# A change to a kernel

A Trainium2 kernel in raw Bass. Each change is traced through the code before it is run; then its result is given, and at the end why.

## The inputs

From the reference program:

~~~python
D_MODEL = 1024
BATCH = 1
SEQ = 256
DEPTH = 2
GRID_W = 64
CTX_LEN = 256
EPS = 1e-6
N_MOD = 6
DN_QK_HEADS = 8
DN_V_HEADS = 16
DN_HEAD_DIM = 128
DN_REP = DN_V_HEADS // DN_QK_HEADS
DN_KEY_W = DN_QK_HEADS * DN_HEAD_DIM
DN_VAL_W = DN_V_HEADS * DN_HEAD_DIM
DN_CONV_W = 2 * DN_KEY_W + DN_VAL_W
DN_IN_W = DN_CONV_W + DN_VAL_W + 4 * DN_V_HEADS
DN_CONV = 5
DN_CHUNK = 64
ATT_Q_HEADS = 8
ATT_KV_HEADS = 2
ATT_GROUP = ATT_Q_HEADS // ATT_KV_HEADS
ATT_HEAD_DIM = 128
ATT_Q_W = ATT_Q_HEADS * ATT_HEAD_DIM
ATT_KV_W = ATT_KV_HEADS * ATT_HEAD_DIM
ATT_IN_W = ATT_Q_W + 2 * ATT_KV_W
ATT_BLOCK = 128
ROPE_THETA = 10000.0
PEER_HEADS = 8
PEER_N_KEYS = 128
PEER_N_EXPERTS = PEER_N_KEYS * PEER_N_KEYS
PEER_QUERY_DIM = 256
PEER_HALF = PEER_QUERY_DIM // 2
PEER_TOPK = 16
PEER_TOKEN_BLOCK = 128
N_DN_LAYERS = (DEPTH + 1) // 2
N_ATT_LAYERS = DEPTH // 2
N_EVEN = (DEPTH + 1) // 2
N_ODD = DEPTH // 2
A_GROUPS = 4
A_CHUNK = 128
A_WIDTH = D_MODEL // 2
B_HEADS = 8
D_FF = 2816
def setup_inputs(seed=0):
    out = dict(first_inputs(seed))
    for name, value in second_inputs(seed + 1).items():
        if name != "x":
            out[name + "_2"] = value
    return out
def setup_inputs(seed=0):
    import zlib
    import numpy as np
    out = dict(_drawn_inputs(seed))
    spreads = {}
    factors = {'norm1_g': 5.161,
     'norm2_g': 4.017,
     'dn_norm_g': 6.973,
     'att_qn_g': 8.0,
     'att_kn_g': 8.0,
     'ev_q_norm_2': 8.0,
     'ev_k_norm_2': 8.0,
     'ev_v_norm_2': 3.838,
     'od_a_re_2': 64.0,
     'od_a_im_2': 18.418,
     'od_log_dt_2': 20.508,
     'od_b_re_2': 31.416,
     'od_b_im_2': 30.04,
     'od_c_re_2': 31.424,
     'od_c_im_2': 31.088,
     'ffn_conv_b_2': 3.439}
    for name, (base, spread) in spreads.items():
        noise = np.random.default_rng([zlib.crc32(name.encode()), seed]).standard_normal(out[name].shape)
        drawn = base * np.exp(spread * noise) if base else spread * noise
        out[name] = jnp.asarray(drawn.astype(out[name].dtype))
    for name, factor in factors.items():
        out[name] = (out[name] * factor).astype(out[name].dtype)
    return out
~~~

## The kernel

This version passes the check below. Parts that the changes do not touch are left out, as marked.

~~~python
import itertools
from contextlib import ExitStack
import numpy as np
import concourse.bass as bass
import concourse.mybir as mybir
F32 = mybir.dt.float32
BF16 = mybir.dt.bfloat16
U32 = mybir.dt.uint32
ALU = mybir.AluOpType
ACT = mybir.ActivationFunctionType
AX = mybir.AxisListType.X
MUL, ADD, SUB = ALU.mult, ALU.add, ALU.subtract
# ... lines 13 to 36 left out
    off, at = {}, 0
# ... lines 38 to 46 left out
    def up(self, name=None):
        self.n += self.step
        if name is not None:
            self.values[name] = self.n
        return self.sem, self.step
    def now(self):
        return self.sem, self.n
    def at(self, name):
        return self.sem, self.values[name] if self.total else 1
# ... lines 56 to 64 left out
        self.bufs, self.landed = bufs, landed
# ... lines 66 to 89 left out
        self.banks = [psum[:, b, :] for b in range(8)]
# ... lines 91 to 98 left out
        self.arena = self.tensor("arena", self.arena_n)
# ... lines 100 to 105 left out
    def lane(self, name):
        return self.count(name, 16)
# ... lines 108 to 118 left out
    def al3(self, a, b, c):
        return self.al(a * b * c).rearrange("p (a b c) -> p a b c", a=a, b=b)
# ... lines 121 to 129 left out
class Stage:
    def __init__(self, k, name):
        self.k, self.name = k, name
        self.P, self.V, self.S, self.G = (k.count(f"{n}_{name}") for n in ("pe", "dve", "act", "pool"))
        self.before = k.stages[-1] if k.stages else None
# ... lines 135 to 155 left out
    def sp(self, e):
        pass
    def turn(self, e, out, in_):
        n = in_.shape[0]
        return e.transpose(out, in_, self.k.const("ident")[0:n, 0:n])
def load_block(k, e, key, W, k0, nk, n0, nw):
    src = W[k0 * 128:(k0 + nk) * 128, n0:n0 + nw].rearrange("(k p) n -> p k n", p=128)
    k.ring.load(e, key, lambda a: a[:, 0:nk * nw].rearrange("p (k n) -> p k n", k=nk), src)
class TokenProj:
    def __init__(self, st, name, hT, KC, W, N, ntile, done, banks=None, base=0):
        self.st, self.name, self.hT, self.KC, self.W, self.N = st, name, hT, KC, W, N
        self.ntile, self.done, self.base = ntile, done, base
        self.banks = list(range(8)) if banks is None else banks
    def cols(self):
        return [(n0, min(512, self.N - n0)) for n0 in range(0, self.N, 512)]
    def rows(self):
        return [(k0, min(4, self.KC - k0)) for k0 in range(0, self.KC, 4)]
    def bank(self, t, n0):
# ... lines 174 to 183 stand in the diff
            for k0, nk in self.rows():
                key = (self.st.name, self.name, n0, k0)
# ... lines 186 to 201 left out
class FeatureProj:
    def __init__(self, st, name, hT, KC, W, N, nt, done, banks, base=0):
        self.st, self.name, self.hT, self.KC, self.W, self.N = st, name, hT, KC, W, N
        self.nt, self.done, self.banks, self.base = nt, done, banks, base
# ... lines 206 to 209 left out
    def sp(self, e):
        for n0 in range(0, self.N, 256):
            load_block(self.st.k, e, (self.st.name, self.name, n0), self.W, 0, self.KC, self.base + n0, 256)
    def pe(self, e, between=None):
        ring, P, nb = self.st.k.ring, self.st.P, len(self.banks)
        for n0 in range(0, self.N, 256):
# ... lines 216 to 233 left out
        self.st, self.tiles, self.hT, self.A, self.B = st, tiles, hT, A, B
# ... lines 235 to 245 left out
        st, S = self.st, self.st.S
# ... lines 247 to 256 left out
        st, S = self.st, self.st.S
# ... lines 258 to 268 left out
        st, V = self.st, self.st.V
# ... lines 270 to 284 left out
        st, V = self.st, self.st.V
# ... lines 286 to 300 left out
        st = self.st
# ... lines 302 to 306 left out
        st = self.st
# ... lines 308 to 319 left out
    def __init__(self, st, name, pieces, banks=(0, 1, 2, 3)):
        self.st, self.name, self.banks = st, name, banks
        self.groups = []
        for src, dst, marks in pieces:
# ... lines 324 to 335 left out
        for g, (src, dst, m, marks) in enumerate(self.groups):
# ... lines 337 to 344 left out
        src, dst, m, marks = self.groups[g]
# ... lines 346 to 360 left out
        self.rows = k.al(128)
# ... lines 362 to 369 left out
    def sp(self, e):
        i = self.k.i
        for n, (name, l) in enumerate(VECS):
            src = i[name] if l is None else i[name][l]
            e.dma_start(self.rows[8 * n:8 * n + 8, :], src.rearrange("(k p) -> k p", p=128)).then_inc(*self.lv.up())
        e.dma_start(self.rows[88:89, :], i["dn_norm_g"]).then_inc(*self.lv.up())
        e.dma_start(self.rows[89:93, :], i["ev_b_spatial_2"][0]).then_inc(*self.lv.up("v"))
# ... lines 377 to 384 left out
    for k0 in (0, 4):
        src = k.i["ada_w"][l][k0 * 128:(k0 + 4) * 128, n * 512:(n + 1) * 512].rearrange("(k p) n -> p k n", p=128)
        ring.load(e, (key, l, n, k0), lambda a: a.rearrange("p (k n) -> p k n", k=4), src)
def pe_ada_rows(st, e, ring, key, l, n, bank, mark):
    for k0 in (0, 4):
# ... lines 390 to 400 left out
        k.gates = [k.lane(f"gates{l}_stored") for l in range(2)]
# ... lines 402 to 404 left out
        self.rows, self.bias, self.bcol = k.al(2048), k.al(128), k.al(16)
        self.lb = k.lane("ada_bias_landed")
    def sp(self, e):
        for n in range(4):
            ada_rows(self.k, e, self.ring, "ada", 0, n)
# ... lines 410 to 419 left out
        k, P, V = self.k, self.P, self.V
# ... lines 421 to 439 left out
        k, V = self.k, self.V
# ... lines 441 to 455 left out
class DeltaNet(Stage):
    def __init__(self, k):
        super().__init__(k, "dn")
        self.W = k.i["dn_w_in"][0]
        self.hT = k.al2(8, 512)
        self.qT, self.kT, self.kt = k.al2(4, 512), k.al2(4, 512), k.al3(4, 4, 128)
        self.vt = k.al3(4, 8, 128)
        self.O = k.al3(4, 8, 128)
        nl = len(LEVELS)
        self.lev = k.al(2 * nl * 16).bitcast(BF16).rearrange("p (d l m) -> p d l m", d=2, l=nl)
        self.cw = k.al2(32, 5)
        self.al_, self.be, self.g = (k.al3(4, 2, 16) for _ in range(3))
# ... lines 468 to 479 stand in the diff
        self.arows = [k.al(512) for _ in range(4)]
        self.gsum, self.crow, self.id64 = self.arows[3], self.tmp[:, 0:128], k.al(64)
        k.top = work + 6688
# ... lines 483 to 485 left out
        k.top = work
        self.bufs = {(hg, d): [k.al3(1, 4, 128)[:, 0] for _ in range(8)] for hg in range(2) for d in range(2)}
# ... lines 488 to 493 stand in the diff
                           for n, a in ((3, 0), (3, 128), (3, 256), (5, 0))] for ch, b in self.bufs.items()}
        self.blocks = {ch: b[0].rearrange("p h m -> p (h m)").rearrange("p (l h m) -> p l h m", l=4, h=4)
                       for ch, b in self.bufs.items()}
# ... lines 497 to 500 left out
        self.st = k.al2(4, 8)
# ... lines 502 to 505 left out
        self.z = [TokenProj(self, f"z{h}", self.hT, 8, self.W, 1024, 4,
                            lambda t, n0, h=h: self.S.at(("z", h, t, n0)), base=4096 + h * 1024) for h in range(2)]
        self.l_lev, self.l_cw, self.l_alog = k.lane("lev_landed"), k.lane("dnconv_landed"), k.lane("alog_landed")
# ... lines 509 to 514 stand in the diff
        return self.k.banks[j % 3 if j < 12 else j % 4]
    def jobs(self, half):
        return [("q", half * 4 + n, n) for n in range(4)] + [("k", 8 + half * 4 + n, n) for n in range(4)] + \
               [("v", 16 + half * 8 + n, n) for n in range(8)]
    def sp(self, e):
        for k0 in (0, 4):
            load_block(self.k, e, ("dn", "gates", k0), self.W, k0, 4, 6144, 64)
        for half in range(2):
            jobs = self.jobs(half)
            for j in range(0, 16, 2):
                load_block(self.k, e, ("dn", "in", half, j), self.W, 0, 8, jobs[j][1] * 128, 256)
                if half == 0 and j == 0:
# ... lines 527 to 539 stand in the diff
    def pool_bias(self, e, half, m):
        for j, (l, n) in enumerate(self.LATE[half][4 * m:4 * m + 4]):
            e.dma_start(self.gb[m % 2][32 * j:32 * j + 2, :], self.k.i["ada_b"][l][512 * n:512 * n + 512].partition_broadcast(2),
                        ).then_inc(*self.l_gb[m % 2].up(("b", half, m)))
    def pool_store(self, e, half, m):
        e.wait_ge(*self.V.at(("fin", half, m)))
        for j, (l, n) in enumerate(self.LATE[half][4 * m:4 * m + 4]):
            e.dma_start(self.k.vecs_d[l, n // 2][:, n % 2 * 512:n % 2 * 512 + 512], self.gb[m % 2][32 * j:32 * j + 2, :],
                        ).then_inc(*self.k.gates[l].up(("m", m)))
        self.k.gates[half].mark("all")
    def pool_late(self, e, half):
        k, G = self.k, self.G
# ... lines 552 to 574 left out
        k, i, G = self.k, self.k.i, self.G
# ... lines 576 to 586 left out
        for half in range(2):
# ... lines 588 to 597 left out
    def pe(self, e):
        k, P, ring = self.k, self.P, self.k.ring
# ... lines 600 to 608 left out
        for k0 in (0, 4):
            e.wait_ge(*ring.ready(("dn", "gates", k0)))
            ws.append(ring.buf(("dn", "gates", k0))[:, 0:256].rearrange("p (k n) -> p k n", k=4) if ring.slot else None)
        for q in range(4):
            for a in range(2):
                m = e.matmul(k.banks[4][64 * a:64 * a + 64, :], ws[a][:, q, :], self.hT[:, 4 * a + q, :], start=q == 0, stop=q == 3,
                             tile_position=(0, 64 * a))
        m.then_inc(*P.up("gp"))
        for k0 in (0, 4):
            ring.free(("dn", "gates", k0), P)
        for half in range(2):
            if half:
                self.meet(e, P, "half")
            for j, (kind, c, n) in enumerate(self.jobs(half)):
# ... lines 623 to 627 left out
                elif j >= 3:
                    e.wait_ge(*self.S.at(("evac", half, j - 3)))
# ... lines 630 to 639 left out
                    self.pe_rows(e, half, j - 1)
                if j < len(self.LATE[half]):
# ... lines 642 to 656 stand in the diff
            for _ in z:
                pass
# ... lines 659 to 700 left out
    def pe_mod(self, e, half, j):
        b = self.k.banks[3]
        if j and j % 4 == 0 and j <= len(self.LATE[half]):
            e.wait_ge(*self.V.at(("arow", half, j - 1)))
            for q in range(4):
                m = e.matmul(b[32 * q:32 * q + 32, :], self.k.const("sel32"), self.arows[q], start=True, stop=True,
                             tile_position=(0, 32 * q))
            m.then_inc(*self.P.up(("fin", half, j // 4 - 1)))
        if half and j == 0:
            e.wait_ge(*self.l_crow.at("c0"))
            self.turn(e, b[:, 0:32], self.crow[0:32, :]).then_inc(*self.P.up("cols0"))
        if half and j == 13:
            e.wait_ge(*self.l_crow.at("c1"))
            e.wait_ge(*self.V.at(("fin", 1, 2)))
            self.turn(e, b[:, 0:64], self.crow[0:64, :]).then_inc(*self.P.up("cols1"))
    def pe_rows(self, e, half, j):
# ... lines 717 to 722 stand in the diff
            e.wait_ge(*self.S.at(("rows", half, j - 4)))
        kind, c, n = self.jobs(half)[j]
        src = self.qT[:, n, :] if kind == "q" else self.cvs[j % 2]
        for t in range(4):
            m = self.turn(e, self.k.banks[4 + j % 4][:, t * 128:(t + 1) * 128], src[:, t * 128:(t + 1) * 128])
        m.then_inc(*self.P.up(("rw", half, j)))
    def pe_keys(self, e, half, n):
        e.wait_ge(*self.V.at(("kts", half)))
        e.wait_ge(*self.S.at(("rows", half, 8 + n)))
# ... lines 732 to 743 left out
    def act(self, e):
        k, S = self.k, self.S
# ... lines 746 to 750 left out
        e.activation(self.sp_, self.g, ACT.Abs, bias=0.0, scale=1.0).then_inc(*S.up())
        e.wait_ge(*S.now())
        e.activation(self.sp_, self.sp_, ACT.Exp, bias=0.0, scale=-1.0).then_inc(*S.up("sp1"))
        e.wait_ge(*self.V.at("sp2"))
        e.activation(self.sp_, self.sp_, ACT.Ln, bias=0.0, scale=1.0).then_inc(*S.up("sp3"))
# ... lines 756 to 758 left out
        for half in range(2):
# ... lines 760 to 762 left out
            for j, (kind, c, n) in enumerate(jobs):
# ... lines 764 to 770 left out
                if j in (13, 15):
                    e.wait_ge(*self.P.at(("kT", half, j - 12)))
                    e.activation(self.kT[:, j - 12, :], k.banks[j - 8], ACT.Copy, bias=0.0, scale=1.0).then_inc(*S.up(("kTe", half, j - 12)))
                if half == 0 and j == 8:
                    e.wait_ge(*self.P.at("sums"))
                    bv = k.banks[6][:, 0:384].rearrange("p (n d w h) -> p n d w h", n=4, d=2, w=3)
# ... lines 777 to 782 stand in the diff
                             bias=0.0, scale=1.0).then_inc(*S.up(("evac", half, j)))
# ... lines 784 to 793 stand in the diff
            e.activation(self.st, self.st, ACT.Sqrt, bias=0.0, scale=1.0).then_inc(*S.up(("osd", half)))
            for n0 in (0, 512):
# ... lines 796 to 803 left out
            for t in range(4):
                e.wait_ge(*self.P.at(("oT", half, t, 4)))
                e.activation(self.oT[:, 4:8, t * 128:(t + 1) * 128], k.banks[t * 2 + 1].rearrange("p (h n) -> p h n", h=4),
                             ACT.Copy, bias=0.0, scale=k.vc[:, 88:89]).then_inc(*S.up(("oT", half)))
    def act_rows(self, e, half, j):
        S = self.S
        kind, c, n = self.jobs(half)[j]
# ... lines 811 to 823 left out
    def dve(self, e):
        k, V = self.k, self.V
# ... lines 826 to 846 left out
        for half in range(2):
# ... lines 848 to 851 left out
            for j, (kind, c, n) in enumerate(self.jobs(half)):
                if half == 0 and j == 8:
# ... lines 854 to 859 stand in the diff
                acc = self.cvs[j % 2].rearrange("p (s t) -> p s t", s=2)
                e.wait_ge(*self.S.at(("evac", half, j)))
                if j >= 2:
                    e.wait_ge(*self.P.at(("rw", half, j - 2)))
# ... lines 864 to 873 left out
            O = self.O
# ... lines 875 to 909 left out
    def place(self, half, ch, i):
        hg, d = ch
        n = ((0, 1, 2, 3) if d == 0 else (1, 0, 3, 2))[i]
        return n, slice(n * 128, (n + 1) * 128), half * 8 + hg * 4
    def near(self):
        out = []
        for other in range(2):
            for b in range(4):
                c = b ^ other
                out.append((slice(32 * b, 32 * b + 32), slice(32 * c, 32 * c + 32), slice(32 * other, 32 * other + 32)))
        for a in range(2):
            out.append((slice(64 * a, 64 * a + 64), slice(64 - 64 * a, 128 - 64 * a), slice(64, 128)))
        return out
# ... lines 923 to 929 left out
    def quarters(self):
        return [slice(32 * b, 32 * b + 32) for b in range(4)]
    def masks(self, d):
        return [self.k.const(n) for n in (("le", "gt") if d == 0 else ("ge", "lt"))]
# ... lines 934 to 955 stand in the diff
        for n in range(4 * self.PHASES + self.LAG):
            if n < 4 * self.PHASES:
# ... lines 958 to 962 left out
    def pe_z_first(self, e, half):
        ring, P, z = self.k.ring, self.P, self.z[half]
        e.wait_ge(*self.V.at((half, 3, self.chains[0], "S")))
        e.wait_ge(*self.V.at((half, 3, self.chains[1], "S")))
        for k0 in (0, 4):
# ... lines 968 to 979 left out
    def pe_chain(self, e, half, pair):
        P, V, S, G = self.P, self.V, self.S, self.G
        wide = lambda a: a.rearrange("p (h n) -> p h n", h=4)
# ... lines 983 to 998 stand in the diff
                    for q in range(2):
                        kq = self.kT[:, ch[0] * 2 + q, n * 128:(n + 1) * 128]
                        m = e.matmul(bv[rows, q, at], kq[:, rows], kq[:, cols], start=True, stop=True, tile_position=(0, rows.start))
                m.then_inc(*P.up(key("kk", ch)))
# ... lines 1003 to 1009 stand in the diff
                m.then_inc(*P.up(key("qk", ch)))
            yield
            for l in range(1, 5):
                for ch in pair:
                    Tc, Pc, Dc, Xc = self.small[ch]
                    X = wide(self.two(ch)[0][:, 256:384])
                    e.wait_ge(*G.at(key(f"lev{l}", ch)))
                    e.wait_ge(*V.at(key(f"P{l - 1}", ch)))
                    for h in range(4):
                        for r in self.quarters():
                            m = e.matmul(X[r, h, :], self.blocks[ch][r, l - 1, h, :], Pc[r, h, :], start=True, stop=True,
                                         tile_position=(r.start, r.start))
# ... lines 1022 to 1033 left out
            for ch in pair if not first else ():
                b1 = self.two(ch)[1]
                St, tok = self.bufs[ch][7].rearrange("p h n -> p (h n)"), self.place(half, ch, i)[1]
# ... lines 1037 to 1045 left out
            for h in range(4):
                for ch in pair:
                    D, Pc, X = self.bufs[ch][1], self.small[ch][1], wide(self.two(ch)[0][:, 256:384])
                    for src, dst in self.corners(5, ch[1]):
                        m = e.matmul(X[dst, h, :], D[src, h, 32:64], Pc[src, h, :], start=True, stop=True,
                                     tile_position=(src.start, dst.start))
# ... lines 1052 to 1100 left out
            for ch in pair:
                Pm, M1 = self.bufs[ch][4], self.bv[ch] if first else self.bufs[ch][6]
                b1 = self.two(ch)[1]
# ... lines 1104 to 1113 left out
            for ch in pair if not first else ():
                b0, tok = self.two(ch)[0], self.place(half, ch, i)[1]
# ... lines 1116 to 1121 left out
            for ch in pair:
                DT, T, b1 = self.bufs[ch][2], self.bufs[ch][3], self.two(ch)[1]
# ... lines 1124 to 1128 left out
            for ch in pair:
                D, T, b0 = self.bufs[ch][1], self.bufs[ch][3], self.two(ch)[0]
                e.wait_ge(*G.at(key("kr", ch)))
                e.wait_ge(*V.at(key("O", ch)))
# ... lines 1133 to 1136 left out
    def keys(self, ch):
        return self.bufs[ch][6].rearrange("p h n -> p (h n)")[:, 0:256].rearrange("p (q n) -> p q n", q=2)
# ... lines 1139 to 1166 stand in the diff
                    e.wait_ge(*P.at(key(f"X{l}", ch)))
                    e.activation(self.small[ch][3], wide(self.two(ch)[0][:, 256:384]), ACT.Copy, bias=0.0,
# ... lines 1169 to 1185 left out
            for ch in pair:
                (src, dst), = self.corners(6, ch[1])
                T, X = self.turned(ch)
                e.wait_ge(*P.at(key("X6", ch)))
                e.activation(T[dst], wide(self.two(ch)[0][:, 256:512])[dst], ACT.Copy, bias=0.0, scale=1.0).then_inc(*S.up())
                e.activation(X[dst], wide(self.two(ch)[0][:, 0:256])[dst], ACT.Copy, bias=0.0, scale=1.0).then_inc(*S.up(key("X6", ch)))
# ... lines 1192 to 1198 left out
            for ch in pair:
                e.wait_ge(*P.at(key("vn", ch)))
# ... lines 1201 to 1208 stand in the diff
        P, V, S, G = self.P, self.V, self.S, self.G
        rep = lambda a: a.unsqueeze(1).to_broadcast([128, 4, 128])
        four = lambda a: a.rearrange("p (h r) n -> p h r n", h=2)
        for i in range(4):
            first = i == 0
# ... lines 1214 to 1233 stand in the diff
                for a, b in ((1, 2), (2, 5)):
                    e.tensor_tensor(self.blocks[ch][:, a - 1:b - 1], Dc.unsqueeze(1).to_broadcast([128, b - a, 4, 32]),
                                    lev[:, a:b].unsqueeze(2).to_broadcast([128, b - a, 4, 32]), MUL).then_inc(*G.up(key(f"lev{a}", ch)))
# ... lines 1237 to 1240 left out
            for ch in pair:
                D, DT = self.bufs[ch][1], self.bufs[ch][2]
                e.tensor_tensor(D[:, :, 32:128], D[:, :, 32:128], beta(ch, 96), MUL).then_inc(*G.up(key("Db", ch)))
                e.wait_ge(*S.at(key("DT", ch)))
                e.tensor_tensor(DT, DT, rep(self.masks(ch[1])[0]), MUL).then_inc(*G.up(key("DTm", ch)))
# ... lines 1246 to 1267 left out
            for ch in pair:
                hg, d = ch
                n, tok, h0 = self.place(half, ch, i)
# ... lines 1271 to 1275 left out
            yield
            yield
# ... lines 1278 to 1287 stand in the diff
            m = j // 4 - 1
            e.wait_ge(*P.at(("fin", half, m)))
            e.wait_ge(*self.l_gb[m % 2].at(("b", half, m)))
            e.tensor_tensor(self.gb[m % 2], b, self.gb[m % 2], ADD).then_inc(*V.up(("fin", half, m)))
# ... lines 1292 to 1304 left out
    def dve_keys(self, e, half, j):
        V, S = self.V, self.S
        if j == 9:
            e.wait_ge(*S.at(("rows", half, 7)))
            for n, ss in enumerate((self.ssq, self.ssk)):
                e.tensor_scalar(ss, ss, 1e-06, None, ADD).then_inc(*V.up(("ssr", half, n)))
        elif j == 10:
# ... lines 1312 to 1316 left out
            for m in range(4):
                e.tensor_tensor(self.kt[:, m], self.kt[:, m], self.ssk[:, m, :].unsqueeze(2).to_broadcast([128, 4, 128]), MUL,
                                ).then_inc(*V.up(("kts", half)))
# ... lines 1320 to 1334 stand in the diff
    def dve_chain(self, e, half, pair):
        P, V, S, G = self.P, self.V, self.S, self.G
# ... lines 1337 to 1340 left out
        for i in range(4):
            first, fresh = i == 0, i in (0, 2)
            key = lambda name, ch: (half, i, ch, name)
# ... lines 1344 to 1353 stand in the diff
                D, kk = self.bufs[ch][1], self.keys(ch)
                n, tok, h0 = self.place(half, ch, i)
# ... lines 1356 to 1358 left out
                e.tensor_tensor(four(Dc), four(D[:, :, 0:32]), sm(kk[:, :, 0:32]), MUL).then_inc(*V.up())
                e.wait_ge(*V.now())
                e.tensor_tensor(Dc, Dc, self.be[:, n, ch[1], h0:h0 + 4].unsqueeze(2).to_broadcast([128, 4, 32]), MUL).then_inc(*V.up(key("Dc", ch)))
                e.wait_ge(*V.now())
                e.tensor_tensor(Tc, Dc, self.lev[:, ch[1], 0].unsqueeze(1).to_broadcast([128, 4, 32]), MUL).then_inc(*V.up())
                e.wait_ge(*V.now())
                e.tensor_tensor(Tc, self.k.const("id32").unsqueeze(1).to_broadcast([128, 4, 32]), Tc, SUB).then_inc(*V.up(key("T0", ch)))
# ... lines 1366 to 1369 left out
            for l in range(1, 5):
# ... lines 1371 to 1378 left out
                if l < 3:
                    D, kk = self.bufs[ch][1], self.keys(ch)
                    e.wait_ge(*G.at(key("Db", ch)))
                    e.tensor_tensor(four(D[:, :, 32:128]), four(D[:, :, 32:128]), sm(kk[:, :, 32:128]), MUL).then_inc(*V.up(key("Dk", ch)))
                else:
                    DT = self.bufs[ch][2]
# ... lines 1385 to 1396 left out
                    e.tensor_tensor(M1, self.bv[ch], M1, SUB).then_inc(*V.up(key("vb", ch)))
# ... lines 1398 to 1405 left out
            for ch in pair:
                gL = self.bufs[ch][0]
                b0, b1 = self.two(ch)
                n = self.place(half, ch, i)[0]
                Ov = self.O[:, n, ch[0] * 4:ch[0] * 4 + 4, :]
                if not first:
                    e.wait_ge(*P.at(key("qS", ch)))
                    e.tensor_tensor(gL, v4(b0), col(self.egc, ch), MUL).then_inc(*V.up())
                    e.wait_ge(*V.now())
                    if fresh:
                        e.wait_ge(*P.at(key("o", ch)))
                        e.tensor_tensor(Ov, gL, v4(b1), ADD).then_inc(*V.up(key("O", ch)))
                    else:
                        e.tensor_tensor(Ov, Ov, gL, ADD).then_inc(*V.up())
                        e.wait_ge(*P.at(key("o", ch)))
                        e.wait_ge(*V.now())
                        e.tensor_tensor(Ov, Ov, v4(b1), ADD).then_inc(*V.up(key("O", ch)))
# ... lines 1423 to 1431 stand in the diff
                b0 = self.two(ch)[0]
                e.wait_ge(*P.at(key("S", ch)))
                if first:
                    e.tensor_copy(St, v4(b0)).then_inc(*V.up(key("S", ch)))
                else:
                    e.tensor_tensor(St, St, col(self.egl, ch), MUL).then_inc(*V.up())
                    e.wait_ge(*V.now())
                    e.tensor_tensor(St, St, v4(b0), ADD).then_inc(*V.up(key("S", ch)))
# ... lines 1440 to 1442 left out
        self.st, self.tiles, self.hT, self.A, self.B = st, tiles, hT, A, B
        self.sq, self.xn, self.var = scr[0], scr[1:3], var
    def act_first(self, e):
        st, S = self.st, self.st.S
# ... lines 1447 to 1459 left out
        st, S = self.st, self.st.S
# ... lines 1461 to 1467 left out
        st, V = self.st, self.st.V
# ... lines 1469 to 1494 left out
        st, v = self.st, self.var[:, n:n + 2]
# ... lines 1496 to 1499 left out
        st = self.st
# ... lines 1501 to 1504 left out
        st = self.st
        e.wait_ge(*st.V.at(("n_x", n)))
        for half in range(2):
# ... lines 1508 to 1569 left out
    def sp(self, e):
        k, l = self.k, self.l
        k.ring.load(e, (self.name, "sk"), lambda a: a.rearrange("p (h d) -> p h d", h=16),
                    k.i["peer_sub_keys"][l].rearrange("h c k d -> k (h c) d"))
        for j in range(0, len(self.jobs), 2):
            load_block(k, e, self.query_key(j), k.i["peer_w_query"][l], 0, 8, self.jobs[j][0] * 128, 256)
        if self.nt > 2:
            self.ahead.sp(e, 0)
            e.wait_ge(*self.V.at(("x", 1)))
            e.dma_start(self.grow, k.vecs_d[l, 5, 1 if self.tiles[2] < 2 else 0].partition_broadcast(128)).then_inc(*self.l_late.up("g"))
            self.ahead.sp(e, 1)
    def pe(self, e):
        k, P, V, S = self.k, self.P, self.V, self.S
        self.enter(e)
        key = (self.name, "sk")
# ... lines 1585 to 1615 left out
        for kind in "qs":
# ... lines 1617 to 1619 left out
        k, P, V, S = self.k, self.P, self.V, self.S
# ... lines 1621 to 1625 left out
        if kind in ("q", "qa", "qb"):
# ... lines 1627 to 1655 left out
        for half in range(2):
# ... lines 1657 to 1660 left out
        k, P, V, S = self.k, self.P, self.V, self.S
# ... lines 1662 to 1679 left out
        k, P, V, S = self.k, self.P, self.V, self.S
# ... lines 1681 to 1719 left out
        for kind in "qs":
# ... lines 1721 to 1723 left out
        k, P, S = self.k, self.P, self.S
# ... lines 1725 to 1739 left out
        for half in range(2):
# ... lines 1741 to 1746 left out
        e.activation(b, b, ACT.Exp, bias=0.0, scale=1.0, accum_out=self.sm[u % 4]).then_inc(*self.S.up(("exp", u)))
# ... lines 1748 to 1767 left out
        k, P, V, S = self.k, self.P, self.V, self.S
# ... lines 1769 to 1804 left out
        V, g = self.V, 16 * u + s
# ... lines 1806 to 1813 left out
        V, S, c = self.V, self.S, slice(2 * q, 2 * q + 2)
# ... lines 1815 to 1824 left out
        k, V = self.k, self.V
# ... lines 1826 to 1835 left out
        V, wrk = self.V, self.wrk[:, 0:n]
# ... lines 1837 to 1849 left out
        P, V, S = self.P, self.V, self.S
# ... lines 1851 to 1901 left out
    e.activation(st, st, ACT.Sqrt, bias=0.0, scale=1.0).then_inc(*S.up((name, "sd")))
# ... lines 1903 to 1905 left out
        self.st, self.place, self.width, self.values, self.scale, self.put = st, place, width, values, scale, put
# ... lines 1907 to 1909 left out
        st, P, V, S = self.st, self.st.P, self.st.V, self.st.S
# ... lines 1911 to 1934 left out
        st, P, V, S = self.st, self.st.P, self.st.V, self.st.S
# ... lines 1936 to 1952 left out
        st, P, V, S = self.st, self.st.P, self.st.V, self.st.S
# ... lines 1954 to 1982 left out
        self.st, self.W = st, k.i["att_w_in"][0]
# ... lines 1984 to 2007 left out
    def sp(self, e, part):
        for n0, k0 in self.blocks()[3 * part:3 * part + 3]:
            load_block(self.st.k, e, ("ahead", n0, k0), self.W, k0, 4, n0, 512)
# ... lines 2011 to 2020 left out
        st, k = self.st, self.st.k
        P, V, S, ring = st.P, st.V, st.S, k.ring
# ... lines 2023 to 2032 left out
        for n0, k0 in self.blocks():
# ... lines 2034 to 2058 left out
        for half in range(2):
# ... lines 2060 to 2066 left out
        for k0 in (0, 4):
# ... lines 2068 to 2113 left out
        st, k = self.st, self.st.k
        P, V, S = st.P, st.V, st.S
# ... lines 2116 to 2122 left out
        e.activation(self.var, self.var, ACT.Sqrt, bias=0.0, scale=1.0).then_inc(*S.up("ax_sd"))
# ... lines 2124 to 2130 left out
        for n0 in (0, 512):
# ... lines 2132 to 2137 left out
        e.activation(self.sd, self.sd, ACT.Sqrt, bias=0.0, scale=1.0).then_inc(*S.up("ax_qsd"))
# ... lines 2139 to 2145 left out
        e.activation(self.varc, self.varc, ACT.Sqrt, bias=0.0, scale=1.0).then_inc(*S.up("ac_sd"))
# ... lines 2147 to 2166 left out
        e.activation(self.sdk, self.sdk, ACT.Sqrt, bias=0.0, scale=1.0).then_inc(*S.up("ax_ksd"))
# ... lines 2168 to 2195 left out
        S = self.st.S
# ... lines 2197 to 2341 left out
    def sp(self, e):
        self.op.sp(e)
# ... lines 2344 to 2567 left out
    def sp(self, e):
        self.proj.sp(e)
        self.out.sp(e)
# ... lines 2571 to 2940 left out
    def sp(self, e):
        self.up.sp(e)
        self.down.sp(e)
# ... lines 2944 to 3038 left out
    def sp(self, e):
        self.pp.sp(e)
        self.gp.sp(e)
# ... lines 3042 to 3083 left out
class S5(Stage):
    def __init__(self, k):
# ... lines 3086 to 3094 left out
        T = k.tables
# ... lines 3096 to 3102 left out
    def sp(self, e):
        self.glu.sp(e)
# ... lines 3105 to 3174 left out
    def pool(self, e):
        T, V, P, G = self.k.tables, self.V, self.P, self.G
# ... lines 3177 to 3183 left out
    def two(self, a):
        return a.unsqueeze(1).to_broadcast([128, 2, 256])
# ... lines 3186 to 3236 left out
    def sp(self, e):
        for c in (self.before.V,):
            if c.total:
                e.wait_ge(c.sem, c.total)
        e.dma_start(self.k.out[0].rearrange("(t p) d -> p t d", p=128), self.k.X[:, 2:4, :]).then_inc(*self.lane.up("out"))
        e.wait_ge(*self.lane.at("out"))
# ... lines 3243 to 3307 left out
~~~

## The check

Each version is built for the chip and then run in the instruction-level simulator with its race detector on. The run must end, and the outputs must be finite and agree with the reference within bounds. A version can fail by a data race, a semaphore race, a deadlock, NaN or inf, wrong values, a read of memory that it has not written, or a refusal by the build. The simulator fills memory that was never written with NaN and refuses most reads of bytes that still belong to an earlier tile. The race detector takes semaphore waits and drains, with what follows from them, as order. Queue order serves between TensorE's matmuls and transposes, except in the row-tile case below; on another engine it does not order a compute instruction's write after an earlier compute instruction's read, whatever the distance. It also counts as data races, when nothing orders them, two engines on one PSUM bank and 32-partition quadrant, reads included; two matmuls from different row tiles of one tiling mode into one bank and quadrant; and two Pool instructions in which different Q7 cores both read or both write the same 16 partitions, the cores being counted from each operand's start partition. A wait on an engine's compute instruction covers its earlier compute instructions. Most reads of SBUF or PSUM bytes last written under another tensor's name are refused, padding included.

## Change 1, to the kernel above

~~~diff
--- before.py
+++ after.py
@@ -174,10 +174,9 @@
         return self.st.k.banks[self.banks[(n0 // 512 * self.ntile + t) % len(self.banks)]]
     def mark(self, t, n0):
         return self.st.P.at((self.name, t, n0))
-    def sp(self, e):
-        for n0, nw in self.cols():
-            for k0, nk in self.rows():
-                load_block(self.st.k, e, (self.st.name, self.name, n0, k0), self.W, k0, nk, self.base + n0, nw)
+    def sp(self, e, a=0, b=None):
+        for (n0, nw), (k0, nk) in list(itertools.product(self.cols(), self.rows()))[a:b]:
+            load_block(self.st.k, e, (self.st.name, self.name, n0, k0), self.W, k0, nk, self.base + n0, nw)
     def pe(self, e, first=0):
         ring, P, nb = self.st.k.ring, self.st.P, len(self.banks)
         for n0, nw in self.cols()[first:]:
@@ -468,12 +467,16 @@
         self.egc, self.erl, self.egl, self.beg = (k.al3(4, 2, 16) for _ in range(4))
         self.gates = k.al3(4, 2, 32)
         self.ssq, self.ssk = k.al2(4, 4), k.al2(4, 4)
+        self.gcs, self.ngc = k.al3(4, 2, 16), k.al3(4, 2, 16)
+        self.gc_d = k.nc.dram_tensor("gc_d", [4, 2, 16, 128], F32, kind="Internal").ap()
+        self.gn_d = k.nc.dram_tensor("gn_d", [4, 2, 4, 16, 128], F32, kind="Internal").ap()
         work = k.top
         scr = k.al(3080)
         A, B = k.mod_cols(0, 0, range(4))
         self.norm = k.first_norm = Norm(self, range(4), self.hT, A, B, scr)
         self.tmp = k.al(2 * nl * 32)
         self.cr = k.al(5 * 128)
+        self.gcr = self.cr[:, 0:128]
         self.rows = k.al2(2, 32)
         self.sp_ = k.al3(4, 2, 16)
         self.r4 = [self.rows[:, n, :].rearrange("p (d h) -> p d h", d=2) for n in range(2)]
@@ -488,6 +491,8 @@
         self.pads = [k.al(520).rearrange("p (s t) -> p s t", s=2) for _ in range(2)]
         self.cvs = [k.al(512) for _ in range(2)]
         self.sqs = k.al(128)
+        self.rb = [[k.arena[:, work + 16384 + 1024 * d + 512 * n:work + 16896 + 1024 * d + 512 * n].rearrange("p (h m) -> p h m", h=4)
+                    for n in range(2)] for d in range(2)]
         self.chains = list(self.bufs)
         self.bv = {ch: k.al3(1, 4, 128)[:, 0] for ch in self.chains}
         self.small = {ch: [b[n].rearrange("p h m -> p (h m)")[:, a:a + 128].rearrange("p (h m) -> p h m", h=4)
@@ -509,6 +514,8 @@
         self.l_gs = k.lane("dn_gate_rows_landed")
         self.l_gb = [k.lane(f"late_ada_bias{n}_landed") for n in range(2)]
         self.l_crow = k.lane("mod_rows_landed")
+        self.l_gc = k.lane("decay_sums_stored")
+        self.l_rb = {ch: k.lane(f"decay_rows{ch[0]}{ch[1]}_landed") for ch in self.chains}
     LATE = [[(0, 4), (0, 5), (0, 6), (0, 7), (0, 8), (0, 9), (0, 10), (0, 11)],
             [(1, 0), (1, 1), (1, 2), (1, 3), (1, 6), (1, 7), (1, 8), (1, 9), (1, 4), (1, 5), (1, 10), (1, 11)]]
     def job_bank(self, j):
@@ -527,13 +534,48 @@
                     self.sp_late(e, 0, 0)
                 elif j > 2:
                     self.sp_late(e, half, j - 2)
-            self.z[half].sp(e)
+            if half == 0:
+                self.sp_sums(e)
+            e.wait_ge(*self.V.at(("fin", half, len(self.LATE[half]) // 4 - 1)))
+            for ch in self.chains:
+                self.sp_rows(e, half, 0, ch)
+            self.z[half].sp(e, 0, 3)
+            e.wait_ge(*self.P.at(("rw", half, 15)))
+            for i in range(1, 4):
+                for ch in self.chains:
+                    hg, d = ch
+                    if hg or i > 1:
+                        e.wait_ge(*self.S.at((half, i - 1 + hg, (1 - hg, d), "DT")))
+                        e.wait_ge(*self.S.at((half, i - 1 + hg, (1 - hg, d), "D")))
+                    self.sp_rows(e, half, i, ch)
+            self.z[half].sp(e, 3)
             if half == 0:
                 for c in (self.P, self.V, self.S, self.G):
                     e.wait_ge(*c.at(("chain", 0)))
                 self.sp_late(e, 1, 0)
             for k0 in range(0, 8, 2):
                 load_block(self.k, e, ("dn", "out", half, k0), self.k.i["dn_w_out"][0], half * 8 + k0, 2, 0, 1024)
+    def sp_sums(self, e):
+        e.wait_ge(*self.V.at("gcr"))
+        e.dma_start(self.gc_d.rearrange("n d h t -> (n d h) t"), self.gcr).then_inc(*self.l_gc.up())
+        for b in range(4):
+            for src, at, w in ((32 * b, 0, 32), (32 * (b ^ 1), 32, 32), (64 - 64 * (b // 2), 64, 64)):
+                e.dma_start(self.gn_d[:, :, b, :, at:at + w].rearrange("n d h t -> (n d) h t"), self.gcr[:, src:src + w],
+                            ).then_inc(*self.l_gc.up("all"))
+        e.wait_ge(*self.l_gc.at("all"))
+    def sp_rows(self, e, half, i, ch):
+        n, tok, h0 = self.place(half, ch, i)
+        near, plain = self.decay_in(i, ch)
+        flat = lambda a: a.rearrange("p h m -> p (h m)")
+        lane = self.l_rb[ch]
+        if i:
+            e.wait_ge(*self.S.at((half, i - 1, ch, "x")))
+        e.dma_start(flat(plain), self.gc_d[n, ch[1], h0:h0 + 4].rearrange("h t -> (h t)").partition_broadcast(128)).then_inc(*lane.up())
+        for b, r in enumerate(self.quarters()):
+            e.dma_start(flat(near)[r], self.gn_d[n, ch[1], b, h0:h0 + 4].rearrange("h t -> (h t)").partition_broadcast(32),
+                        ).then_inc(*lane.up((half, i)))
+    def decay_in(self, i, ch):
+        return self.rb[ch[1]] if i else self.bufs[ch][1:3]
     def sp_late(self, e, half, j):
         for l, n in self.LATE[half][j:j + 2]:
             ada_rows(self.k, e, self.aring, "late", l, n)
@@ -642,15 +684,12 @@
                     self.pe_late(e, half, j)
                 if half == 0 and j == 8:
                     self.pe_sums(e)
+                if half == 0 and j == 9:
+                    e.wait_ge(*self.S.at("gcs"))
+                    self.turn(e, k.banks[6][:, 384:512], self.gcs.rearrange("p n d h -> p (n d h)")).then_inc(*P.up("gcr"))
                 if j >= 11 and j < 15:
                     self.pe_keys(e, half, j - 11)
-            for ch in self.chains[0:2]:
-                e.wait_ge(*self.S.at(("evac", half, 13 if ch == self.chains[0] else 15)))
-                self.pe_decay(e, half, 0, ch)
             self.pe_rows(e, half, 15)
-            for ch in self.chains[2:4]:
-                e.wait_ge(*self.S.at(("rows", half, 13 if ch == self.chains[2] else 15)))
-                self.pe_decay(e, half, 0, ch)
             z = self.pe_z_first(e, half)
             self.in_turns(self.pe_chain, e, half, z)
             P.mark(("chain", half))
@@ -717,6 +756,8 @@
         if half == 0 and j == 1:
             e.wait_ge(*self.V.at("gate"))
         e.wait_ge(*self.S.at(("silu", half, j)))
+        if half == 0 and j == 10:
+            e.wait_ge(*self.V.at("gcr"))
         if j >= 12:
             e.wait_ge(*(self.S if j % 2 else self.V).at(("kTe", half, j - 12)))
         elif j >= 4:
@@ -777,6 +818,9 @@
                     for t in range(4):
                         for w, dst in enumerate((self.egc, self.erl, self.egl)):
                             e.activation(dst[:, t], bv[:, t, :, w, :], ACT.Exp, bias=0.0, scale=1.0).then_inc(*S.up("sums"))
+                    for dst, sign in ((self.gcs, 1.0), (self.ngc, -1.0)):
+                        for t in range(4):
+                            e.activation(dst[:, t], bv[:, t, :, 0, :], ACT.Copy, bias=0.0, scale=sign).then_inc(*S.up("gcs"))
                 e.wait_ge(*self.P.at(("cv", half, j)))
                 e.wait_ge(*(self.V.at(("conv", half, j - 2)) if j >= 2 else self.V.at(("pads", half))))
                 e.activation(self.pads[j % 2][:, :, 2:258], self.job_bank(j).rearrange("p (s t) -> p s t", s=2), ACT.Copy,
@@ -784,10 +828,12 @@
                 e.wait_ge(*self.V.at(("conv", half, j)))
                 dst = self.qT[:, n, :] if kind == "q" else self.cvs[j % 2]
                 e.activation(dst, self.cvs[j % 2], ACT.Silu, bias=0.0, scale=1.0).then_inc(*S.up(("silu", half, j)))
-            self.act_decay(e, half, 0, self.chains[0])
+            e.wait_ge(*k.gates[half].at("all"))
             self.act_rows(e, half, 15)
-            for ch in self.chains[1:]:
-                self.act_decay(e, half, 0, ch)
+            for ch in self.chains:
+                self.act_near(e, half, 0, ch)
+                for name in ("D", "DT"):
+                    self.act_decay(e, half, 0, ch, name)
             self.in_turns(self.act_chain, e, half)
             self.meet(e, S, ("chain", half))
             e.wait_ge(*self.V.at(("om", half)))
@@ -854,6 +900,9 @@
                     e.wait_ge(*self.S.at("sums"))
                     e.wait_ge(*self.S.at("be"))
                     e.tensor_tensor(self.beg, self.be, self.egc, MUL).then_inc(*V.up("beg"))
+                if half == 0 and j == 10:
+                    e.wait_ge(*self.P.at("gcr"))
+                    e.tensor_copy(self.gcr, k.banks[6][:, 384:512]).then_inc(*V.up("gcr"))
                 self.dve_mod(e, half, j)
                 self.dve_keys(e, half, j)
                 p = self.pads[j % 2]
@@ -934,22 +983,7 @@
     def two(self, ch):
         b = 2 * (ch[0] * 2 + ch[1])
         return self.k.banks[b], self.k.banks[b + 1]
-    def pe_decay(self, e, half, i, ch, names=("DT", "D")):
-        gL, le = self.bufs[ch][0], self.masks(ch[1])[0]
-        b0, b1 = self.two(ch)
-        e.wait_ge(*self.V.at((half, i, ch, "gL")))
-        for name in names:
-            if i:
-                e.wait_ge(*self.V.at((half, i - 1, ch, "O" if name == "DT" else "S")))
-            if name == "DT":
-                for h in range(4):
-                    m = e.matmul(b1[:, h * 128:(h + 1) * 128], gL[:, h, :], le, start=True, stop=True)
-            else:
-                bv = b0.rearrange("p (h n) -> p h n", h=4)
-                for rows, cols, at in self.near():
-                    m = e.matmul(bv[rows, :, at], le[:, rows], gL[:, :, cols], start=True, stop=True, tile_position=(0, rows.start))
-            m.then_inc(*self.P.up((half, i, ch, name)))
-    PHASES, LAG = 28, 14
+    PHASES, LAG = 24, 12
     def in_turns(self, program, e, half, behind=()):
         first, second = (program(e, half, self.chains[a:a + 2]) for a in (0, 2))
         behind = iter(behind)
@@ -983,16 +1017,13 @@
         for i in range(4):
             first = i == 0
             key = lambda name, ch: (half, i, ch, name)
-            for name in ("DT", "D"):
-                for ch in pair:
-                    if not first:
-                        self.pe_decay(e, half, i, ch, (name,))
-                    yield
             for ch in pair:
                 n = self.place(half, ch, i)[0]
                 bv = self.two(ch)[0][:, 0:256].rearrange("p (q n) -> p q n", q=2)
-                e.wait_ge(*S.at(key("D", ch)))
+                if not first:
+                    e.wait_ge(*V.at((half, i - 1, ch, "S")))
                 if first:
+                    e.wait_ge(*S.at(("rows", half, 15)))
                     e.wait_ge(*S.at(("kTe", half, 3)))
                     e.wait_ge(*V.at(("kTe", half, 2)))
                 for rows, cols, at in self.near():
@@ -1003,7 +1034,8 @@
                 yield
             for ch in pair:
                 b1, tok = self.two(ch)[1], self.place(half, ch, i)[1]
-                e.wait_ge(*S.at(key("DT", ch)))
+                if not first:
+                    e.wait_ge(*V.at((half, i - 1, ch, "O")))
                 for q in range(2):
                     m = e.matmul(b1[:, q * 128:(q + 1) * 128], self.kT[:, ch[0] * 2 + q, tok], self.qT[:, ch[0] * 2 + q, tok],
                                  start=True, stop=True)
@@ -1139,28 +1171,36 @@
     def turned(self, ch):
         return [self.bufs[ch][n].rearrange("p h n -> p (h n)")[:, a:a + 256].rearrange("p (h n) -> p h n", h=4)
                 for n, a in ((3, 0), (5, 128))]
-    def act_decay(self, e, half, i, ch, names=("DT", "D")):
-        for name in names:
-            n = 1 if name == "DT" else 0
-            e.wait_ge(*self.P.at((half, i, ch, name)))
-            e.activation(self.bufs[ch][1 + n], self.two(ch)[n].rearrange("p (h n) -> p h n", h=4), ACT.Exp, bias=0.0,
-                         scale=1.0).then_inc(*self.S.up((half, i, ch, name)))
+    def act_near(self, e, half, i, ch):
+        n, tok, h0 = self.place(half, ch, i)
+        near, plain = self.decay_in(i, ch)
+        e.wait_ge(*self.l_rb[ch].at((half, i)))
+        for h in range(4):
+            a, c = h0 + h, ch[1]
+            e.activation(near[:, h, :], near[:, h, :], ACT.Relu, bias=self.ngc[:, n, c, a:a + 1], scale=1.0).then_inc(*self.S.up())
+            e.activation(plain[:, h, :], plain[:, h, :], ACT.Relu, bias=self.gcs[:, n, c, a:a + 1], scale=-1.0,
+                         ).then_inc(*self.S.up((half, i, ch, "x")))
+    def act_decay(self, e, half, i, ch, name):
+        n = 1 if name == "DT" else 0
+        if i:
+            e.wait_ge(*self.P.at((half, i - 1, ch, "o" if n else "S")))
+        e.wait_ge(*self.S.at((half, i, ch, "x")))
+        e.activation(self.bufs[ch][1 + n], self.decay_in(i, ch)[n], ACT.Exp, bias=0.0, scale=-1.0).then_inc(*self.S.up((half, i, ch, name)))
     def act_chain(self, e, half, pair):
         P, V, S, G = self.P, self.V, self.S, self.G
         wide = lambda a: a.rearrange("p (h n) -> p h n", h=4)
         for i in range(4):
             first = i == 0
             key = lambda name, ch: (half, i, ch, name)
-            for name in ("DT", "D"):
-                for ch in pair:
-                    if not first:
-                        self.act_decay(e, half, i, ch, (name,))
-                    yield
             for ch in pair:
+                if not first:
+                    self.act_decay(e, half, i, ch, "D")
                 e.wait_ge(*P.at(key("kk", ch)))
                 e.activation(self.keys(ch), self.two(ch)[0][:, 0:256].rearrange("p (q n) -> p q n", q=2), ACT.Copy, bias=0.0,
                              scale=1.0).then_inc(*S.up(key("kk", ch)))
                 yield
+            for ch in pair if not first else ():
+                self.act_decay(e, half, i, ch, "DT")
             yield
             for l in range(1, 5):
                 for ch in pair:
@@ -1201,8 +1241,10 @@
                 e.activation(self.bufs[ch][3], wide(self.two(ch)[1]), ACT.Copy, bias=0.0, scale=1.0).then_inc(*S.up(key("vn", ch)))
                 yield
             yield
-            yield
-            yield
+            for ch in pair:
+                if i < 3:
+                    self.act_near(e, half, i + 1, ch)
+                yield
             yield
             yield
     def pool_chain(self, e, half, pair):
@@ -1214,20 +1256,11 @@
             key = lambda name, ch: (half, i, ch, name)
             beta = lambda ch, w: self.be[:, self.place(half, ch, i)[0], ch[1], half * 8 + ch[0] * 4:half * 8 + ch[0] * 4 + 4].unsqueeze(
                 2).to_broadcast([128, 4, w])
-            for ch in pair:
-                n = self.place(half, ch, i)[0]
-                if first:
-                    e.wait_ge(*P.at(key("DT", ch)))
-                    e.wait_ge(*S.at(("rows", half, 15)))
-                    e.memset(self.bufs[ch][4], 0.0).then_inc(*G.up(key("zero", ch)))
-                elif i == 1:
-                    e.wait_ge(*P.at((half, 0, ch, "vn")))
-                else:
-                    e.wait_ge(*V.at((half, i - 1, ch, "vb")))
-                e.tensor_tensor(self.bv[ch], self.vt[:, n, ch[0] * 4:ch[0] * 4 + 4, :], beta(ch, 128), MUL).then_inc(*G.up(key("bv", ch)))
-                yield
-            yield
-            yield
+            for ch in pair if first else ():
+                e.wait_ge(*V.at(("fin", half, len(self.LATE[half]) // 4 - 1)))
+                e.wait_ge(*S.at(("rows", half, 15)))
+                e.memset(self.bufs[ch][4], 0.0).then_inc(*G.up(key("zero", ch)))
+                self.pool_values(e, half, 0, ch)
             for ch in pair:
                 Dc, lev = self.small[ch][2], self.lev[:, ch[1]]
                 e.wait_ge(*V.at(key("Dc", ch)))
@@ -1278,10 +1311,17 @@
             yield
             yield
             yield
-            yield
-            yield
-            yield
-            yield
+            for ch in pair:
+                if i < 3:
+                    e.wait_ge(*(V.at(key("vb", ch)) if i else P.at(key("vn", ch))))
+                    self.pool_values(e, half, i + 1, ch)
+                yield
+            yield
+            yield
+    def pool_values(self, e, half, i, ch):
+        n, tok, h0 = self.place(half, ch, i)
+        e.tensor_tensor(self.bv[ch], self.vt[:, n, ch[0] * 4:ch[0] * 4 + 4, :],
+                        self.be[:, n, ch[1], h0:h0 + 4].unsqueeze(2).to_broadcast([128, 4, 128]), MUL).then_inc(*self.G.up((half, i, ch, "bv")))
     def dve_mod(self, e, half, j):
         k, P, V, b = self.k, self.P, self.V, self.k.banks[3]
         if j and j % 4 == 0 and j <= len(self.LATE[half]):
@@ -1320,15 +1360,6 @@
         if j in (12, 14):
             e.wait_ge(*self.P.at(("kT", half, j - 12)))
             e.tensor_copy(self.kT[:, j - 12, :], self.k.banks[j - 8]).then_inc(*V.up(("kTe", half, j - 12)))
-        if j == 14:
-            e.wait_ge(*self.k.gates[half].at("all"))
-            for ch in self.chains:
-                self.dve_decay(e, half, 0, ch)
-    def dve_decay(self, e, half, i, ch):
-        n, tok, h0 = self.place(half, ch, i)
-        e.tensor_tensor(self.bufs[ch][0], self.masks(ch[1])[1].unsqueeze(1).to_broadcast([128, 4, 128]),
-                        self.g[:, n, ch[1], h0:h0 + 4].unsqueeze(2).to_broadcast([128, 4, 128]),
-                        MUL).then_inc(*self.V.up((half, i, ch, "gL")))
     def dve_turn(self, e, src, dst):
         a, b = (x.rearrange("p h n -> p (h n)") for x in (src, dst))
         return e.transpose(b, a)
@@ -1344,10 +1375,6 @@
             def col(a, ch):
                 n, tok, h0 = self.place(half, ch, i)
                 return a[:, n, ch[1], h0:h0 + 4].unsqueeze(2).to_broadcast([128, 4, 128])
-            yield
-            yield
-            yield
-            yield
             sm = lambda a: a.unsqueeze(2).to_broadcast([128, 2, 2, a.shape[2]])
             for ch in pair:
                 Tc, Pc, Dc, Xc = self.small[ch]
@@ -1423,9 +1450,6 @@
                 else:
                     e.wait_ge(*P.at(key("o", ch)))
                     e.tensor_copy(Ov, v4(b1)).then_inc(*V.up(key("O", ch)))
-                if i < 3:
-                    e.wait_ge(*V.now())
-                    self.dve_decay(e, half, i + 1, ch)
                 yield
             for ch in pair:
                 St = self.bufs[ch][7]
~~~

### Trace

1. Hunks in order.
- `TokenProj.sp` takes a slice `a:b` of the same block list.
- Init adds `gcs`, `ngc`, DRAM `gc_d`/`gn_d`, `gcr = cr[:, 0:128]`, `rb` at work+16384, and lanes `l_gc` and `l_rb` per chain.
- SP: `sp_sums`, `sp_rows`, z loads split 3 + rest.
- PE: a "gcr" transpose into bank 6, columns 384:512; `pe_decay` gone; a guard before rows 10; PHASES/LAG 24/12; new waits before kk and qk.
- ACT: `gcs`/`ngc` copies, the gates wait, `act_near`, a new `act_decay`.
- Pool: `pool_values` moved to the previous trip's tail.
- DVE: the gcr copy; `dve_decay` gone.

2. Is the formula the same? Forward, the old DT[p,m] summed `gt[q,p]*g[q]*le[q,m]`, i.e. p<q<=m, which is gc_m-gc_p, and 0 for m<p. New `plain` = relu(gcs_p - gc_m), then Exp with scale -1: exp(gc_m-gc_p), or 1 for m<p. That matches if w=0 is the inclusive sum, as its exp `egc` scaling the state term implies. D uses relu(gc_col - gc_p), giving exp(gc_p-gc_col). The reverse direction is symmetric. Gates must be non-positive decays for the clamp; the `Abs`/`Exp`/`Ln` softplus lines fit that.

3. Near layout. `near()` puts block b at 0:32, b^1 at 32:64, the other half at 64:128. `sp_sums` copies sources 32*b, 32*(b^1) and 64-64*(b//2): b=0 gives 0, 32, 64; b=3 gives 96, 64, 0. Both agree. Row (n d h) of `gcr` is column (n d h) of contiguous `gcs`. `gn_d[n, d, b, h0:h0+4]` is 512 contiguous values for 32 partitions.

4. Are the DMAs legal? The `gn_d` destination is [8,16,w] against a [128,w] source: equal counts and the same order, ranks different. (n d) merges with stride 8192, while h cannot merge (16*128=2048). The SBUF side takes partitions from dim 0 only, as the Trainium skill requires on its DMA page. Whether the builder wants equal shapes is not shown; a residual risk.

5. Bank 6 in half 0. PE at j=8 runs sums into 0:384, ACT reads it for the exps and then `gcs`; PE at j=9 waits S "gcs" and transposes; DVE at j=10 waits P "gcr" and copies. The next user is rows 10 (4+10%4=6), issued by PE at j=11 after `e.wait_ge(*self.V.at("gcr"))`. Rows 8 and 9 go to banks 4 and 5. No conflict, no cycle: ACT's j=8 copies wait only for sums, issued by PE at j=8.

6. Where does `gcr` lie? 3080 plus `tmp` beyond work, so around work+3500, inside `bufs[(0,0)][6]`. `keys` writes buffer 6 only after ACT passed `l_rb`, whose DMAs SP issued after `l_gc.at("all")`. Stores are therefore finished. Earlier users of `cr` are in left-out lines.

7. Does `rb` collide? `bufs` takes 4*8*512=16384 words, then pads 1040 and cvs 1024: 16384..18448. `rb` is 16384..18432, inside pads and cvs, before `sqs`. Trip 1 is loaded after `P.at(("rw", half, 15))`, itself after silu 15, hence after conv 15 read the pads and silu 15 wrote cvs. PE's read of cvs is that rw. In half 1 the pads have their own ("pads", half) mark; its body is left out, but the mark per half is consistent with rewritten edges.

8. Sharing of `rb[d]`. SP order at i=1: (0,0), (0,1), then (1,0) waiting for S (1,(0,0),"DT") and "D". At i=2, (0,0) waits for (1,(1,0)) "DT" and "D". Each reload follows both Exp reads. At i=3 the same holds.

9. Lane values. Each `sp_rows` posts 5*16=80 on the chain's own lane. The next use waits S "x" of i-1, which ACT posts after waiting for the lane at i-1. So intermediate completions of two trips cannot mix. Half 1, i=0 follows the chain waits of half 0. `l_gc` is waited at its full total. Closed.

10. Can SP deadlock? z has 2 column groups by 2 row groups, four blocks; three are loaded before the row loops, the fourth after. `pe_z_first` uses the first two, only after trip 3's S. With at least three ring slots, loads 0-2 need only frees of earlier projection blocks. The slot count is left out.
ACT: the second pair's near for trip 1 falls at about global phase 12+20=32, while the first pair's D/DT for trip 1 falls at 24-26. The first pair's near for trip 2 is near 44, the second's D/DT for trip 1 at 36-38. SP can satisfy both.

11. Phases. PE loses 4 yields, ACT loses 4 and swaps 2 for 2, Pool loses 4 at the head and keeps its tail count, DVE loses 4: 28-4=24 on each. Consistent with `PHASES`.

12. Trip 0 writes `bufs[ch][1:3]` by DMA, at work+512..1536, 4608..5632, 8704..9728, 12800..13824, from V "fin" m=2 (DVE j=12). Late users? `scr` is over. `arows` is read by PE "fin", which DVE waited for. Late weights end by j=11, before it. `gb` is still being read by `pool_store`, and SP does not wait for gates. Its address is left out; it lies after work+6688. With four 2048 slots ahead of it, it is at 14880..15904, buffers 5-7 of chain (1,1); placed first, 6688..7712, buffers 5-7 of chain (0,1). Neither meets 1:3. Buffers 5-7 are touched only after ACT's gates wait. Three slots would collide, but nothing printed shows that.

13. Are the PE waits enough without D/DT? At trip 0 kk waits S rows 15, which follows evac 15 and earlier row reads; `kTe` 2 and 3 are waited. qk follows on the same queue. At later trips kk waits V "S" (the last reader of b0) and qk waits V "O" (the last reader of b1). The PSUM hazard by bank and quadrant, named on the Trainium skill's PSUM page, is covered.

14. ACT reuse. D overwrites `bufs[1]` after P "S" of i-1, DT overwrites `bufs[2]` after P "o": their last matmul uses. `act_decay` waits S "x" for its own in-place results. `ngc`/`gcs` as bias columns are ordered through PE's S "gcs" wait and ACT's later P waits. D still precedes ACT's kk mark, so DVE's Dc behind kk sees it; Pool's DT mask has `S.at(key("DT", ch))`.

15. Pool. `bv` for i+1 waits P "vn" at i=0 and V "vb" afterwards, the old conditions. At trip 0 the memset of buffer 4 (6144..6656 lies over `arows`) waits V fin and S rows 15, the latter behind gates. Pool's `bufs[0]` writes wait V "Dc", which comes after the previous gL use.

16. Weighing. The riskiest new access is the shared `rb` reload, closed by SP's waits on the other chain's "D" and "DT". What stays open is hidden: the `gb` address, the ring depth, and the builder's view of [8,16,w] against [128,w]. No printed line gives a failure, so the forecast is a pass.

Verdict before the run: it passes the check (chance of passing: 77 in 100).

### Result

The version passed the check.

## Why change 1 passed

A near version failed with a semaphore race:

~~~text
SemaphoreRace: Activation (I-26109) waits for semaphore $141 decay_rows00_landed >= 80, which can be met by SP (I-218) (incremented it to 16), SP (I-219) (incremented it to 32), SP (I-220) (incremented it to 48), SP (I-221) (incremented it to 64), SP (I-222) (incremented it to 80) and also by SP (I-219) (incremented it to 32), SP (I-220) (incremented it to 48), SP (I-221) (incremented it to 64), SP (I-222) (incremented it to 80), SP (I-245) (incremented it to 96): on hardware the wait may pass after either.
~~~

From that version to this one:

~~~diff
--- before.py
+++ after.py
@@ -561,7 +561,6 @@
         for b in range(4):
             for src, at, w in ((32 * b, 0, 32), (32 * (b ^ 1), 32, 32), (64 - 64 * (b // 2), 64, 64)):
-                for n in range(8):
-                    e.dma_start(self.gn_d[n // 2, n % 2, b][:, at:at + w], self.gcr[16 * n:16 * n + 16, src:src + w],
-                                ).then_inc(*self.l_gc.up("all"))
+                e.dma_start(self.gn_d[:, :, b, :, at:at + w].rearrange("n d h t -> (n d) h t"), self.gcr[:, src:src + w],
+                            ).then_inc(*self.l_gc.up("all"))
         e.wait_ge(*self.l_gc.at("all"))
     def sp_rows(self, e, half, i, ch):
@@ -570,4 +569,6 @@
         flat = lambda a: a.rearrange("p h m -> p (h m)")
         lane = self.l_rb[ch]
+        if i:
+            e.wait_ge(*self.S.at((half, i - 1, ch, "x")))
         e.dma_start(flat(plain), self.gc_d[n, ch[1], h0:h0 + 4].rearrange("h t -> (h t)").partition_broadcast(128)).then_inc(*lane.up())
         for b, r in enumerate(self.quarters()):
~~~

Each chain has one lane in `self.l_rb`. Every `sp_rows` posts five DMA increments of 16 on it, so ACT's trip 0 wait in `act_near` is for 80. The weak place is trip 1 of the first chains. In `sp`, the guard `if hg or i > 1:` skips `(0, 0)` and `(0, 1)` at `i == 1`, and `P.at(("rw", half, 15))` says nothing about ACT having passed the wait.

The line that keeps it right is `e.wait_ge(*self.S.at((half, i - 1, ch, "x")))` under `if i:`. ACT posts "x" only after its wait on that lane, so trip 1 increments cannot start before then.

The near version lacks this wait. Its message gives I-218 to I-222 as one way to 80, and I-219 to I-222 plus I-245 as another. I-245, raising the lane to 96, is likely trip 1's first DMA standing in for I-218. The deciding rule is in the message, and the Trainium skill's DMA page states the same hazard: two DMAs in flight on one semaphore can satisfy a wait before the earlier one has landed. Trip 0 rows could then be read stale; on a chip, not run. Chains with `hg == 1` were already held at trip 1 by the other chain's "D" and "DT", which ACT posts after all trip 0 lane waits.

The trace in hindsight. The forecast was right. Step 9 decided it: five increments of 16 make 80, and reuse waits for S "x", which ACT posts after its lane wait. Recounting bears out the near-block table, the 24 phases, the buffer ranges and the four z blocks. Step 12 is false for half 0: `LATE[0]` has 8 entries, so SP waits there for V "fin" m=1 (DVE j=8), and `sp_sums` has already waited for V "gcr" (DVE j=10); m=2 at j=12 holds only for half 1. The slip does no harm, since half 0's late rows end at j=7 and its last "fin" comes before those DMAs. Step 16 ranks the `rb` reload as riskiest, while the near version broke at the lane. The pass settles for builder and simulator the doubt in step 4 about [8,16,w] against [128,w]. Steps 6, 10 and 12 rested partly on left-out lines: the earlier users of `cr`, the ring depth and the address of `gb`; no failure arose from them in this run.

To carry over. When a change makes several DMAs per trip share one semaphore across trips, check for every trip and every chain, the first reuse included, that the issuer waits either for something the consumer posts after its own wait on that semaphore or for the increments which that wait counts; a guard that protects only the buffers may skip a case.
